# A change to a kernel

A Trainium2 kernel in Tile. Each change is traced through the code before it is run; then its result is given, and at the end why.

## The inputs

From the reference program:

~~~python
D_MODEL = 1024
BATCH = 1
SEQ = 512
DEPTH = 2
N_MIXERS = 3
ROPE_THETA = 500000.0
NORM_EPS = 1e-6
BLOCK = 128
NEG_INF = -1e30
SWA_HEADS = 16
SWA_KV_HEADS = 4
SWA_HEAD_DIM = D_MODEL // SWA_HEADS
SWA_GROUP = SWA_HEADS // SWA_KV_HEADS
SWA_WINDOW = 128
SWA_ROT = SWA_HEAD_DIM // 4
RWKV_HEAD_DIM = 64
RWKV_HEADS = D_MODEL // RWKV_HEAD_DIM
RWKV_DECAY_LORA = 64
RWKV_A_LORA = 64
RWKV_GATE_LORA = 160
RWKV_GN_EPS = 64e-5
MLA_HEADS = 16
MLA_NOPE = 64
MLA_ROPE = 32
MLA_V = 64
MLA_Q_LORA = 384
MLA_KV_LORA = 256
FFN_DIM = 2816
CONV_WIDTH = 3
F32 = jnp.float32
DEPTH_2 = 1
N_MEM = 256
A_HEADS = 4
A_HEAD_DIM = 64
A_V_DIM = 2 * A_HEAD_DIM
B_GROUPS = ((128, 1), (512, 4), (2048, 16))
B_HEADS_PER_GROUP = 4
B_HEAD_DIM = 128
C_HEADS = 4
C_HEAD_DIM = 128
N_BRANCHES = 3
BRANCH_WIDTH = 512
D_FF = -(-8 * D_MODEL // (3 * 256)) * 256
Q_BLOCK = 128
EPS = 1e-6
ALIBI_MAX_BIAS = 8.0
A_QK_COLS = A_HEADS * 2 * A_HEAD_DIM
A_V_COLS = A_HEADS * A_V_DIM
D_IN = sum(IN_SIZES)
def setup_inputs(seed=0):
    out = dict(first_inputs(seed))
    for name, value in second_inputs(seed + 1).items():
        if name != "x":
            out[name + "_2"] = value
    return out
def setup_inputs(seed=0):
    import zlib
    import numpy as np
    out = dict(_drawn_inputs(seed))
    spreads = {}
    factors = {'swa_q_gain': 6.419,
     'swa_k_gain': 5.587,
     'swa_sinks': 8.0,
     'rwkv_w1': 4.434,
     'rwkv_w2': 4.402,
     'rwkv_lnx_b': 7.229,
     'norm_mix_2': 4.928,
     'b_gate_2': 8.0,
     'a_q_norm_2': 8.0,
     'a_k_norm_2': 8.0,
     'a_lambda_q2_2': 44.368,
     'a_lambda_k2_2': 200.0,
     'a_subln_2': 29.43,
     'b_q_norm_2': 8.0,
     'b_k_norm_2': 8.0,
     'mem_norm_2': 8.0,
     'c_q_norm_2': 8.0,
     'c_k_norm_2': 8.0,
     'norm_ffn_2': 5.373}
    for name, (base, spread) in spreads.items():
        noise = np.random.default_rng([zlib.crc32(name.encode()), seed]).standard_normal(out[name].shape)
        drawn = base * np.exp(spread * noise) if base else spread * noise
        out[name] = __import__('jax').numpy.asarray(drawn.astype(out[name].dtype))
    for name, factor in factors.items():
        out[name] = (out[name] * factor).astype(out[name].dtype)
    return out
~~~

## The kernel

This version passes the check below. Parts that the changes do not touch are left out, as marked.

~~~python
from contextlib import ExitStack, contextmanager
import concourse.bass as bass
import concourse.tile as tile
import numpy as np
from concourse import mybir
F32 = mybir.dt.float32
F32R = mybir.dt.float32r
AF = mybir.ActivationFunctionType
ALU = mybir.AluOpType
AX = mybir.AxisListType
PSUM = bass.MemoryType.PSUM
P = 128
T = 512
D = 1024
KB = D // P
NT = T // P
FF = 2816
FB = FF // P
EPS = 1e-6
class Builder:
    def __init__(self, tc, ctx, ap, blocks=33):
        self.tc, self.nc, self.ap = tc, tc.nc, ap
        self.dp = ctx.enter_context(tc.tile_pool(name="drm", bufs=1, space=bass.MemoryType.DRAM))
        self.bp = ctx.enter_context(tc.tile_pool(name="blk", bufs=blocks))
        self.cp = ctx.enter_context(tc.tile_pool(name="cst", bufs=1))
        self.flip, self.dram, self.mem = 0, {}, None
    def blk(self, dt=F32, shape=None):
        return self.bp.tile(shape or [P, T], dt, name="b", tag="b")
    @contextmanager
    def phase(self, name, blocks, weights=True, **banks):
        self.nph = blocks
        with ExitStack() as st:
            def pool(tag, **kw):
                return st.enter_context(self.tc.tile_pool(name=name + tag, bufs=1, reuse_waits="tile", **kw))
            if weights:
                self.wp = pool("w")
            self.ph = pool("")
            if banks:
                st.enter_context(self.psum(name, **banks))
            yield
    @contextmanager
    def psum(self, name, **banks):
        self.banks = banks
        with self.tc.tile_pool(name=name + "p", bufs=1, reuse_waits="tile", space=PSUM) as self.pp:
            yield
    def pb(self, dt=F32):
        return self.ph.tile([P, T], dt, name="pb", tag="pb", bufs=self.nph)
    def lin(self):
        return self.bank("lin")
    def bank(self, tag):
        return self.pp.tile([P, T], F32, name=tag, tag=tag, bufs=self.banks[tag])
    def acc(self):
        return self.bank("acc")
    def att(self):
        return self.bank("att")
    def po(self):
        return self.bank("po")
    def sml(self, n, tag="s", bufs=None, dt=F32):
        return self.ph.tile([P, n], dt, name=tag, tag=f"{tag}{n}", bufs=bufs or 4)
    def const(self, name, dt=F32, pool=None):
        shape = list(self.ap[name].shape)
        t = (pool or self.cp).tile(shape, dt, name=name, tag=name)
        self.nc.sync.dma_start(out=t, in_=self.ap[name])
        return t
    def weights(self, src):
        nc = self.nc
        n = src.shape[-1]
        raw = self.wp.tile([P, 1024], F32, name="raw", tag="raw", bufs=4)
        nc.sync.dma_start(out=raw[:, :n], in_=src)
        wh = self.wp.tile([P, 1024], F32R, name="wh", tag="wh", bufs=2)
        wl = self.wp.tile([P, 1024], F32R, name="wl", tag="wl", bufs=2)
        nc.scalar.activation(wh[:, :n], raw[:, :n], AF.Copy)
        nc.vector.tensor_tensor(out=wl[:, :n], in0=raw[:, :n], in1=wh[:, :n].bitcast(F32), op=ALU.subtract)
        return wh, wl
    def split(self, src, h=None, l=None):
        nc = self.nc
        if h is None:
            h, l = self.blk(F32R), self.blk(F32R)
        nc.scalar.activation(h, src, AF.Copy)
        nc.vector.tensor_tensor(out=l, in0=src, in1=h.bitcast(F32), op=ALU.subtract)
        return h, l
    def mm3(self, ps, wh, wl, xh, xl, start, stop, shared=False):
        mm = self.nc.tensor.matmul
        mm(ps, lhsT=wh, rhs=xh, start=start, stop=False, skip_group_check=shared)
        mm(ps, lhsT=wh, rhs=xl, start=False, stop=False, skip_group_check=shared)
        mm(ps, lhsT=wl, rhs=xh, start=False, stop=stop, skip_group_check=shared)
    @staticmethod
    def end(steps):
        while True:
            try:
                next(steps)
            except StopIteration as stop:
                return stop.value
    def lin_block(self, src, hs, nt=T):
        return self.end(self.block_steps(src, hs, nt))
    def block_steps(self, src, hs, nt=T):
        kb = len(hs)
        ps = self.lin()
        for k0 in range(0, kb, 8):
            k1 = min(kb, k0 + 8)
            wh, wl = self.weights(src[:, k0 * P:k1 * P])
            for k in range(k0, k1):
                c = slice((k - k0) * P, (k - k0 + 1) * P)
                self.mm3(ps[:, :nt], wh[:, c], wl[:, c], hs[k][0], hs[k][1], k == 0, k == kb - 1)
                if k % 4 == 3:
                    yield
        return ps
    def lin_tok(self, src, hs, cols, nt=NT, t0=0):
        return self.end(self.tok_steps(src, hs, cols, nt, t0))
    def tok_steps(self, src, hs, cols, nt=NT, t0=0):
# ... lines 111 to 114 left out
        ps = [banks[t // per][:, t % per * cols:(t % per + 1) * cols] for t in range(nt)]
        for k0 in range(0, kb, step):
            k1 = min(kb, k0 + step)
            wh, wl = self.weights(src[:, k0 * cols:k1 * cols])
            for k in range(k0, k1):
                c = slice((k - k0) * cols, (k - k0 + 1) * cols)
                for t in range(nt):
                    s = slice((t0 + t) * P, (t0 + t + 1) * P)
                    self.mm3(ps[t], hs[k][0][:, s], hs[k][1][:, s], wh[:, c], wl[:, c], k == 0 and t % per == 0,
                             k == kb - 1, True)
                if k % 2:
                    yield
        return ps
    class Norm:
        def __init__(self, b, gain, parts=True):
            self.b, self.gain, self.hs, self.sum, self.parts = b, gain, [], None, parts
        def feed(self, x):
            b, nc = self.b, self.b.nc
            if self.parts:
# ... lines 134 to 137 left out
                nc.vector.scalar_tensor_tensor(out=l, in0=x, scalar=g, in1=h.bitcast(F32), op0=ALU.mult,
                                               op1=ALU.subtract)
                self.hs.append((h, l))
            sq = b.blk()
            nc.scalar.activation(sq, x, AF.Square)
# ... lines 143 to 148 left out
        def rows(self):
            b, nc = self.b, self.b.nc
            ps = b.acc()
            nc.tensor.matmul(ps, lhsT=b.ones, rhs=self.sum, start=True, stop=True)
            return b.rsqrt(ps, 1.0 / D, b.eps, b.blk())
        def cols(self):
            b, nc = self.b, self.b.nc
            ps = b.acc()
            for t in range(NT):
                nc.tensor.matmul(ps[:, t:t + 1], lhsT=self.sum[:, t * P:(t + 1) * P], rhs=b.ones[:, 0:1],
                                 start=True, stop=True)
            return b.rsqrt(ps[:, :NT], 1.0 / D, b.eps, b.sml(NT, "rc", 2))
    def rsqrt(self, src, scale, bias, out):
        self.nc.scalar.activation(out, src, AF.Ln, scale=scale, bias=bias)
        self.nc.scalar.activation(out, out, AF.Exp, scale=-0.5)
        return out
    def log_exp(self):
        self.tc.keep_in_program_order(self.nc.scalar.preload_act_table_set("natural_log_exp_and_others"))
    def evac(self, out, in_):
        self.flip ^= 1
        if self.flip:
            self.nc.scalar.activation(out, in_, AF.Copy)
        else:
            self.nc.vector.tensor_copy(out, in_)
    def setup(self):
        nc = self.nc
        self.ident = self.const("c_ident")
        self.ones = self.cp.tile([P, P], F32, name="ones", tag="ones")
        nc.vector.memset(self.ones, 1.0)
        self.epst = self.cp.tile([P, 1], F32, name="epst", tag="epst")
# ... lines 179 to 181 left out
        self.x = []
        for n in range(KB):
            t = self.blk()
            nc.sync.dma_start(out=t, in_=self.ap["xT"][:, n * T:(n + 1) * T])
            self.x.append(t)
    def v(self, name):
        o, n = VEC[name]
        return self.vec[:, o:o + n]
    def swa(self, norm):
        nc, ap = self.nc, self.ap
        self.log_exp()
        mask = self.const("c_swa_mask", pool=self.ph)
        rope = self.const("c_swa_rope", pool=self.ph)
        gain = self.const("r_swa", pool=self.ph)
        gq = self.ph.tile([P, 64], F32, name="gq", tag="gq")
# ... lines 197 to 199 left out
        nsink = self.ph.tile([P, 16], F32, name="nsink", tag="nsink")
        nc.vector.tensor_scalar(nsink, sinks, -1.0, None, op0=ALU.mult)
        kT = [self.ph.tile([P, 4, T], F32R, name=f"swa_k{i}", tag=f"swa_k{i}") for i in range(2)]
        vt = [self.ph.tile([P, 256], F32, name="v", tag="v", bufs=4) for _ in range(NT)]
        def begin(ps, t):
            raw = self.pb()
            nc.scalar.activation(raw[:, :256], ps, AF.Copy, scale=rc[:, t:t + 1])
            sq = self.pb()
            nc.scalar.activation(sq[:, :256], raw[:, :256], AF.Square)
            ss = self.sml(4, "ss", 6)
            nc.vector.tensor_reduce(ss, sq[:, :256].rearrange("p (h d) -> p h d", d=64), axis=AX.X, op=ALU.add)
            self.rsqrt(ss, 1.0 / 64, self.eps, ss)
            return raw, ss
        def heads(raw, ss, t, g):
# ... lines 214 to 225 left out
            return n3
        def keys(t, raw, ss):
            kn = heads(raw, ss, t, gk)[:, :, None, :].to_broadcast([P, 4, 2, 64])
            kd = [self.pb(F32R).rearrange("p (h two d) -> p h two d", two=2, d=64) for _ in range(2)]
            nc.scalar.activation(kd[0], kn, AF.Copy)
            nc.vector.tensor_tensor(out=kd[1], in0=kn, in1=kd[0].bitcast(F32), op=ALU.subtract)
            for i in range(2):
                ps = self.acc()
                for j in range(4):
                    nc.tensor.transpose(ps[:, j * P:(j + 1) * P], kd[i][:, j].rearrange("p two d -> p (two d)").bitcast(F32),
                                        self.ident)
                self.evac(kT[i][:, :, t * P:(t + 1) * P], ps.rearrange("p (h t) -> p h t", t=P))
        qT = {}
        def queries(g, t, raw, ss):
            qn = heads(raw, ss, t, gq)
            q = self.pb(F32R)
            q4 = q.rearrange("p (h two d) -> p h two d", two=2, d=64)
            nc.scalar.activation(q4[:, :, 0], qn, AF.Copy)
            nc.vector.tensor_tensor(out=q4[:, :, 1], in0=qn, in1=q4[:, :, 0].bitcast(F32), op=ALU.subtract)
            return g, t, q
        def stack(g, t, q):
            ps = self.acc()
            for j in range(4):
                nc.tensor.transpose(ps[:, j * P:(j + 1) * P], q[:, j * P:(j + 1) * P].bitcast(F32), self.ident)
            qT[g, t] = self.blk(F32R)
            self.evac(qT[g, t], ps)
        groups = [(i, kvh) for kvh in range(4) for i in range(NT)]
        def window(i):
            lo, hi = max(0, i - 1), min(NT, i + 2)
            return lo, hi - lo
        def scores(i, kvh):
            lo, nb = window(i)
            res = []
            for j in range(4):
                ps = self.att()
                for m in range(2):
                    nc.tensor.matmul(ps[:, :nb * P], lhsT=qT[kvh, i][:, j * P:(j + 1) * P],
                                     rhs=kT[m][:, kvh, lo * P:(lo + nb) * P], start=m == 0, stop=m == 1)
                res.append(ps)
            return res
        def softmax(i, kvh, ps):
# ... lines 267 to 271 left out
            for j in range(4):
                s = self.pb() if kvh < 2 else self.blk()
                nc.vector.tensor_tensor_reduce(out=s[:, :w], in0=ps[j][:, :w], in1=mk, scale=1.0, scalar=-3e38,
                                               op0=ALU.add, op1=ALU.max, accum_out=mx[:, j:j + 1])
                sc.append(s)
            neg = self.sml(4, "ng", 6)
            nc.vector.scalar_tensor_tensor(out=neg, in0=mx, scalar=-1.0, in1=nsink[:, 4 * kvh:4 * kvh + 4],
# ... lines 279 to 283 left out
            for j in range(4):
                nc.scalar.activation(sc[j][:, :w], sc[j][:, :w], AF.Exp, bias=neg[:, j:j + 1],
                                     accum_out=sm[:, j:j + 1])
            nc.vector.tensor_tensor(out=den, in0=den, in1=sm, op=ALU.add)
            nc.vector.reciprocal(den, den)
            return sc, den
        def turn(i, kvh, sc, den):
            lo, nb = window(i)
            pts = []
            for kb in range(nb):
                ps = self.acc()
                for j in range(4):
                    nc.tensor.transpose(ps[:, j * P:(j + 1) * P], sc[j][:, kb * P:(kb + 1) * P], self.ident)
                pt = self.pb()
                self.evac(pt, ps)
                pts.append(pt)
            return pts, den
        def values(i, kvh, pts, den):
# ... lines 302 to 313 left out
        def finish(i, kvh, ot):
            if i == 0:
                oT.extend((self.pb(F32R), self.pb(F32R)) for _ in range(2))
            ps = self.acc()
            for j in range(2):
                nc.tensor.transpose(ps[:, j * P:(j + 1) * P], ot[:, j * P:(j + 1) * P], self.ident)
            for j in range(2):
                h, l = oT[2 * kvh + j]
                c = slice(i * P, (i + 1) * P)
                nc.scalar.activation(h[:, c], ps[:, j * P:(j + 1) * P], AF.Copy)
                nc.vector.tensor_tensor(out=l[:, c], in0=ps[:, j * P:(j + 1) * P], in1=h[:, c].bitcast(F32),
                                        op=ALU.subtract)
        oT = []
        def project(part):
            nonlocal rc
            ps = yield from self.tok_steps(ap["swa_w"][part], norm.hs, 256)
            if part == 4:
                rc = norm.cols()
            if part == 5:
                for t in range(NT):
                    nc.scalar.activation(vt[t], ps[t], AF.Copy, scale=rc[:, t:t + 1])
            else:
                todo[part] = [(t, *begin(ps[t], t)) for t in range(NT)]
        def run(steps):
            for _ in steps:
                pass
        todo, rc = {}, None
        with self.psum("swa1", lin=2, att=3, acc=3):
            run(project(4))
            steps = project(5)
            for t in todo[4]:
                keys(*t)
                next(steps, None)
            run(steps)
            run(project(0))
            steps = project(1)
            for t in todo[0]:
                stack(*queries(0, *t))
                next(steps, None)
# ... lines 353 to 355 left out
            for n in range(len(groups) + stages[-1][0]):
# ... lines 357 to 364 left out
                if last:
                    stack(*last)
                last = queries(g + 1, *todo[g + 1][i]) if g < 3 else None
                for back, stage in stages:
                    m = n - back
# ... lines 370 to 374 left out
        return oT
    def project(self, src, hs, norm, perm=False):
        def order(t):
            return t.rearrange("p (i r) -> p r i", r=4) if perm else t
        for n in range(KB):
            ps = self.lin_block(src[n], hs)
            x = self.blk()
            self.nc.vector.tensor_tensor(out=x.rearrange("p (r i) -> p r i", r=4) if perm else x, in0=order(self.x[n]),
                                         in1=order(ps), op=ALU.add)
            self.x[n] = x
            if norm is not None:
                norm.feed(x)
    def rwkv_front(self, norm):
        nc, ap = self.nc, self.ap
        C = 64
        NC = T // C
        self.log_exp()
        rb = norm.rows()
        bones = self.const("c_rw_bones", pool=self.ph)
        rst = self.const("c_rw_rst", pool=self.ph)
        oka = self.ph.tile([P, KB], F32, name="oka", tag="oka")
        ka = self.v("k_a")
        nc.vector.tensor_scalar(oka, ka, -1.0, 1.0, op0=ALU.mult, op1=ALU.add)
        g = self.v("norm_tok1")
        mu = self.v("mu")
        hp, xx = [], []
        def mix(i, get=self.pb):
            hs = []
            for n in range(KB):
                if len(hp) == n:
                    h = self.ph.tile([P, T + 2], F32, name="h", tag="h", bufs=KB)
                    nc.gpsimd.memset(h[:, 0:1], 0.0)
                    nc.gpsimd.memset(h[:, T + 1:T + 2], 0.0)
                    nc.vector.scalar_tensor_tensor(out=h[:, 1:T + 1], in0=self.x[n], scalar=g[:, n:n + 1], in1=rb,
                                                   op0=ALU.mult, op1=ALU.mult)
                    s = self.ph.tile([P, T], F32, name="xx", tag="xx", bufs=KB)
                    nc.vector.tensor_tensor(out=s, in0=h[:, 0:T], in1=h[:, 2:T + 2], op=ALU.add)
                    nc.vector.scalar_tensor_tensor(out=s, in0=s, scalar=0.5, in1=h[:, 1:T + 1], op0=ALU.mult,
                                                   op1=ALU.subtract)
                    self.spill("x", n, self.x[n])
                    hp.append(h)
                    xx.append(s)
                m = self.blk()
                nc.vector.scalar_tensor_tensor(out=m, in0=xx[n], scalar=mu[:, i * KB + n:i * KB + n + 1],
                                               in1=hp[n][:, 1:T + 1], op0=ALU.mult, op1=ALU.add)
                hs.append(self.split(m, get(F32R), get(F32R)))
            return hs
        def block(name, p, hs, keep=True):
            t = self.blk()
            self.evac(t, self.lin_block(ap[f"rw_{name}"][p], hs))
            if keep:
                self.spill(name, p, t)
            return t
        def padded():
            return self.ph.tile([P, NC, C + 1], F32, name="cp", tag="cp", bufs=3)
        for _ in self.mem or self.memory():
            pass
        hs = mix(0)
        self.x = [None] * KB
        def first(i, name, j, func):
            ps = self.lin_block(ap[f"rw_{name}1"][j], low[i])
            if func is not None:
                t = self.blk()
                nc.scalar.activation(t, ps, func)
                ps = t
            return self.split(ps)
        low = {1: mix(1), 4: mix(4, self.blk)}
        for p in (0, 1, 2):
            block("r", p, hs)
        zw = first(1, "w", 0, AF.Tanh)
        low[5] = mix(5)
        for p in (3, 4):
            block("r", p, hs)
        sg = [first(5, "g", j, AF.Sigmoid) for j in range(2)]
        hk = mix(2)
        za = first(4, "a", 0, None)
        for p in (5, 6, 7):
            block("r", p, hs)
        hv = mix(3)
        def low_rank(p):
            col = slice(p, p + 1)
            a = []
            for d in range(2):
                wh, wl = self.weights(ap["rw_l2"][d][p])
                for i, (n, z) in enumerate((("w", zw), ("a", za))):
                    ps = self.lin()
                    self.mm3(ps, wh[:, i * P:(i + 1) * P], wl[:, i * P:(i + 1) * P], z[0], z[1], True, True)
                    bias = self.v(n + "0")[:, d * KB + p:d * KB + p + 1]
                    if i:
                        a.append(self.blk())
                        nc.scalar.activation(a[d], ps, AF.Sigmoid, bias=bias)
                    else:
                        t, cp = padded(), padded()
                        nc.vector.memset(t[:, :, 0:1], 0.0)
                        nc.scalar.activation(t[:, :, 1:], ps.rearrange("p (c t) -> p c t", t=C), AF.Sigmoid, bias=bias)
                        nc.vector.tensor_tensor_scan(out=cp.rearrange("p c t -> p (c t)"), data0=rst,
                                                     data1=t.rearrange("p c t -> p (c t)"), initial=0.0,
                                                     op0=ALU.mult, op1=ALU.add)
                        if d:
                            nc.vector.tensor_tensor(out=t, in0=cp[:, :, C:].to_broadcast([P, NC, C + 1]), in1=cp,
                                                    op=ALU.subtract)
                            cp = t
                        self.spill(f"c{d}", p, cp.rearrange("p c t -> p (c t)"))
            t = self.blk()
            self.evac(t, self.lin_block(ap["rw_g2"][p], sg))
            self.spill("g", p, t)
            k = block("k", p, hk, False)
            sq = self.blk()
            nc.scalar.activation(sq, k, AF.Square, scale=self.v("k_k")[:, col])
            ps = self.acc()
            nc.tensor.matmul(ps, lhsT=bones, rhs=sq, start=True, stop=True)
            nc.vector.tensor_scalar(sq, ps, 1e-24, None, op0=ALU.max)
            return k, sq, a
        def keys(p, k, sq, a):
            col = slice(p, p + 1)
            self.rsqrt(sq, 1.0, 0.0, sq)
            kk = self.blk()
            nc.vector.scalar_tensor_tensor(out=kk, in0=k, scalar=self.v("k_k")[:, col], in1=sq, op0=ALU.mult,
                                           op1=ALU.mult)
            self.spill("kk", p, kk)
            for d in range(2):
                b = self.blk()
                nc.vector.tensor_tensor(out=b, in0=kk, in1=a[d], op=ALU.mult)
                self.spill(f"b{d}", p, b)
                nc.scalar.activation(a[d], a[d], AF.Identity, scale=ka[:, col], bias=oka[:, col])
                nc.vector.tensor_tensor(out=a[d], in0=a[d], in1=k, op=ALU.mult)
                self.spill(f"k{d}", p, a[d])
            r = self.fetch("r", p)
            nc.vector.tensor_tensor(out=sq, in0=a[0], in1=a[1], op=ALU.add)
            nc.vector.scalar_tensor_tensor(out=r, in0=r, scalar=self.v("r_k")[:, col], in1=sq, op0=ALU.mult,
                                           op1=ALU.mult)
            ps = self.acc()
            nc.tensor.matmul(ps, lhsT=bones, rhs=r, start=True, stop=True)
            t = block("v", p, hv)
            nc.vector.tensor_tensor(out=r, in0=t, in1=ps, op=ALU.mult)
            self.spill("bonus", p, r)
        todo = []
        for p in range(0, KB, 2):
            done, todo = todo, [(n, *low_rank(n)) for n in (p, p + 1)]
            self.log_exp()
            for t in done:
                keys(*t)
        for t in todo:
            keys(*t)
    def spill(self, name, p, t):
        if name not in self.dram:
            self.dram[name] = self.dp.tile([KB, P, t.shape[-1]], F32, name=f"{name}d")
        self.nc.sync.dma_start(out=self.dram[name][p], in_=t)
    def fetch(self, name, p, t=None):
        t = self.blk() if t is None else t
        self.nc.sync.dma_start(out=t, in_=self.dram[name][p])
        return t
    def rwkv_scan(self):
        nc, ap = self.nc, self.ap
        C = 64
        NC = T // C
        CD = float(np.exp(-0.5))
        masks = self.const("c_rw_mask", pool=self.ph)
        bones = self.const("c_rw_bones", pool=self.ph)
        cent = self.const("c_rw_cent", pool=self.ph)
        gne = self.ph.tile([P, 1], F32, name="gne", tag="gne")
        nc.vector.memset(gne, 64e-5)
        self.log_exp()
        def c3(t):
            return t.rearrange("p (c t) -> p c t", t=C)
        def lane():
            return self.ph.tile([P, 32, 32], F32, name="lane", tag="lane", bufs=3)
        def prepare(p, q, at):
            kk, r = self.fetch("kk", p), self.fetch("r", p)
            res = []
            for d in range(2):
                e = self.ph.tile([P, NC, C + 1], F32, name="cp", tag="cp", bufs=3)
                self.fetch(f"c{d}", p, e.rearrange("p c t -> p (c t)"))
                b, k = (self.fetch(f"{n}{d}", p) for n in "bk")
                ei, ee = (e[:, :, 1:], e[:, :, :C]) if d == 0 else (e[:, :, :C], e[:, :, 1:])
                iv = self.pb()
                nc.scalar.activation(c3(iv), ei, AF.Exp, scale=CD)
                nc.scalar.activation(e, e, AF.Exp, scale=-CD)
                dc = self.ph.tile([P, NC], F32, name="dc", tag="dc", bufs=8)
                nc.vector.tensor_copy(dc, e[:, :, C if d == 0 else 0])
                ar = [self.pb(), self.pb()]
                bk = [self.pb(), self.pb()]
                ro, ao = (0, C) if d == 0 else (C, 0)
                def put(tiles, off, i0, i1, scalar=None):
                    for h in range(2):
                        o = tiles[h].rearrange("p (c x) -> p c x", x=2 * C)[:, :, off:off + C]
                        s = slice(h * 4, h * 4 + 4)
                        if scalar is None:
                            nc.vector.tensor_tensor(out=o, in0=i0[:, s], in1=i1[:, s], op=ALU.mult)
                        else:
                            nc.vector.scalar_tensor_tensor(out=o, in0=i0[:, s], scalar=scalar, in1=i1[:, s],
                                                           op0=ALU.mult, op1=ALU.mult)
# ... lines 567 to 570 left out
                for h in range(2):
                    ps = [self.acc() for j in range(2)]
                    for c in range(4):
                        s = slice(c * P, (c + 1) * P)
                        for j in range(2):
                            nc.tensor.matmul(ps[j][:, s], lhsT=bk[h][64 * j:64 * j + 64, s],
                                             rhs=ar[h][64 * j:64 * j + 64, s], start=True, stop=True)
                    for j in range(2):
                        nc.vector.tensor_tensor(
# ... lines 580 to 583 left out
                for h in range(2):
# ... lines 585 to 589 left out
                    nc.scalar.activation(t, ps, AF.Copy)
                    bt.append(t)
                res.append([ar, bt, None, dc])
            return res
        def values(res, v):
            uvs = [[], []]
            for h in range(2):
# ... lines 597 to 603 left out
                for d in range(2):
# ... lines 605 to 607 left out
                    nc.scalar.activation(t[vo:vo + C, :], ps[vo:vo + C, :], AF.Copy)
                    uvs[d].append(t)
            for d in range(2):
                res[d][2] = uvs[d]
        def invert(at):
            quads = [(1, 0), (1, 32), (0, 64), (0, 96)]
            lo, hi = slice(0, 64), slice(64, 128)
            X = lane()
# ... lines 616 to 618 left out
            L = lane()
            nc.vector.transpose(out=L[hi], in_=X[hi].rearrange("p m t -> p t m"))
            nc.vector.transpose(out=L[lo].rearrange("p i j -> p j i"), in_=X[lo].rearrange("p m t -> p t m"))
            X = lane()
            nc.vector.tensor_copy(X, L)
            nc.vector.memset(X.rearrange("p i j -> p (i j)")[:, 0:1024:33], 1.0)
            for j in range(1, 31):
                n = 31 - j
                tmp = self.ph.tile([P, 256], F32, name="tmp", tag="tmp", bufs=2)[:, :n * j].rearrange("p (n j) -> p n j", j=j)
# ... lines 628 to 635 left out
            E = lane()
# ... lines 637 to 640 left out
            for h in range(2):
                ps = self.bank("chn")
                for m in range(16):
                    for d in range(2):
                        a, b = spec[d]
                        nc.tensor.matmul(ps[b:b + 32, m * 32:(m + 1) * 32], lhsT=at[d][h][a:a + 32, m, b:b + 32],
                                         rhs=et[a:a + 32, h * 16 + m, :], start=True, stop=True)
                for d in range(2):
                    b = spec[d][1]
                    nc.scalar.activation(q[b:b + 32, h * 16:h * 16 + 16, :],
                                         ps[b:b + 32].rearrange("p (m x) -> p m x", x=32), AF.Copy)
            for h in range(2):
                ps = self.bank("chn")
                for m in range(16):
                    for d in range(2):
                        a, b = spec[d]
                        nc.tensor.matmul(ps[a:a + 32, m * 32:(m + 1) * 32], lhsT=q[b:b + 32, h * 16 + m, :],
                                         rhs=E[b:b + 32, h * 16 + m, :], start=True, stop=True)
                for d in range(2):
                    a, b = spec[d]
# ... lines 661 to 664 left out
        def chain(g, prep, at):
            st, ys = {}, []
            for q in range(2):
                values(prep[q], self.fetch("v", 2 * g + q))
                ys.append(self.bank("yt"))
                for d in range(2):
                    s = self.ph.tile([P, P], F32, name="st", tag="st", bufs=8)
# ... lines 672 to 674 left out
            rows = [(slice(0, C), slice(C, P)), (slice(C, P), slice(0, C))]
            def mm(out, lhsT, rhs, start=False):
                nc.tensor.matmul(out, lhsT=lhsT, rhs=rhs, start=start, stop=True, skip_group_check=True)
            def copy(q, out, in_, scale=None):
                if q == 0:
                    nc.scalar.activation(out, in_, AF.Copy, scale=1.0 if scale is None else scale)
                elif scale is None:
                    nc.vector.tensor_copy(out, in_)
                else:
                    nc.vector.tensor_scalar(out, in_, scale, None, op0=ALU.mult)
            def before(step, q):
                b = self.bank("chn")
                ops = []
                for d in range(2):
                    ar, bt, uv, dc = prep[q][d]
                    c = step if d == 0 else NC - 1 - step
                    h, c4 = c // 4, c % 4
                    ops.append((ar[h][:, c4 * P:c4 * P + P], bt[h][:, c4 * P:c4 * P + P],
                                uv[h][:, c4 * P:c4 * P + P], dc[:, c:c + 1], st[q, d],
                                [at[d][h][:, (q * 2 + j) * 4 + c4] for j in range(2)],
# ... lines 695 to 700 left out
            for step in range(NC):
                last = step == NC - 1
                nxt = []
                for q in range(2):
# ... lines 705 to 711 left out
                    w = self.ph.tile([P, P], F32, name="w", tag="w", bufs=4)
# ... lines 713 to 721 left out
                    if not last:
# ... lines 723 to 725 left out
                        for ar, bt, uv, dc, s, m, y, n, rr, aa in ops:
                            copy(q, s, n, dc)
                        nxt.append(before(step + 1, q))
                    for d, (ar, bt, uv, dc, s, m, y, n, rr, aa) in enumerate(ops):
                        for j in range(2):
# ... lines 731 to 733 left out
        def finish(p, y):
            col = slice(p, p + 1)
            g, v = self.fetch("g", p), self.fetch("bonus", p)
            yt, sq = self.blk(), self.blk()
            nc.scalar.activation(yt, y, AF.Copy)
            ps = self.acc()
            nc.tensor.matmul(ps, lhsT=cent, rhs=yt, start=True, stop=True)
            nc.scalar.activation(yt, ps, AF.Copy)
            nc.scalar.activation(sq, yt, AF.Square)
            ps = self.acc()
            nc.tensor.matmul(ps, lhsT=bones, rhs=sq, start=True, stop=True)
            self.rsqrt(ps, 1.0 / 64, gne, sq)
            nc.vector.tensor_tensor(out=yt, in0=yt, in1=sq, op=ALU.mult)
            nc.scalar.activation(yt, yt, AF.Identity, scale=self.v("lnx_w")[:, col], bias=self.v("lnx_b")[:, col])
            nc.vector.tensor_tensor(out=yt, in0=yt, in1=v, op=ALU.add)
            nc.vector.tensor_tensor(out=yt, in0=yt, in1=g, op=ALU.mult)
            self.spill("z", p, yt)
        ats, prep = {}, {}
        def ready(g, q):
            if q == 0:
                ats[g] = [[self.ph.tile([P, 16, P], F32, name="at", tag="at", bufs=8) for h in range(2)]
                          for d in range(2)]
            prep[g, q] = prepare(2 * g + q, q, ats[g])
# ... lines 757 to 767 left out
    def rwkv_out(self, norm):
        zs = [self.split(self.fetch("z", n), self.pb(F32R), self.pb(F32R)) for n in range(KB)]
        self.x = [self.fetch("x", n) for n in range(KB)]
        self.project(self.ap["rw_o"], zs, norm)
    def conv_ffn(self, i, norm):
        nc, ap = self.nc, self.ap
        self.log_exp()
        rb = norm.rows()
        gs = []
        cw = self.v(f"conv{i}")
        def conv(ps, n):
            u = self.ph.tile([P, T + 2], F32, name="u", tag="u", bufs=3)
            nc.gpsimd.memset(u[:, 0:1], 0.0)
            nc.gpsimd.memset(u[:, T + 1:T + 2], 0.0)
            nc.vector.tensor_tensor(out=u[:, 1:T + 1], in0=ps, in1=rb, op=ALU.mult)
            a = self.blk()
            o = 4 * n
            nc.scalar.activation(a, u[:, 0:T], AF.Identity, scale=cw[:, o:o + 1], bias=cw[:, o + 3:o + 4])
            for s in (1, 2):
                nc.vector.scalar_tensor_tensor(out=a, in0=u[:, s:s + T], scalar=cw[:, o + s:o + s + 1], in1=a,
                                               op0=ALU.mult, op1=ALU.add)
            return a
        for n in range(FB):
            ga = conv(self.lin_block(ap[f"ffn_up{i}"][n], norm.hs), n)
            va = conv(self.lin_block(ap[f"ffn_up{i}"][FB + n], norm.hs), FB + n)
            nc.scalar.activation(ga, ga, AF.Silu)
            nc.vector.tensor_tensor(out=va, in0=va, in1=ga, op=ALU.mult)
            gs.append(self.split(va, self.pb(F32R), self.pb(F32R)))
        return gs
    def head_norm(self, ps, rows, ones, dim, gain, out, n=T):
        self.norm_end(*self.norm_begin(ps, rows, n), ones, dim, gain, out, n)
        return out
    def norm_begin(self, ps, rows, n=T):
        nc = self.nc
        raw = self.blk()
        nc.vector.tensor_tensor(out=raw[:, :n], in0=ps, in1=rows[:, :n], op=ALU.mult)
        sq = self.blk()
        nc.scalar.activation(sq[:, :n], raw[:, :n], AF.Square)
        return raw, sq
    def norm_end(self, raw, sq, ones, dim, gain, out, n=T):
        nc = self.nc
        p2 = self.acc()
        nc.tensor.matmul(p2[:, :n], lhsT=ones, rhs=sq[:, :n], start=True, stop=True)
        self.rsqrt(p2[:, :n], 1.0 / dim, self.eps, sq[:, :n])
        halves = [(out, slice(0, P))] if not isinstance(out, list) else list(zip(out, (slice(0, 64), slice(64, P))))
        for t, c in halves:
            nc.vector.scalar_tensor_tensor(out=t[c], in0=raw[c, :n], scalar=gain[c], in1=sq[c, :n], op0=ALU.mult,
                                           op1=ALU.mult)
    def memory(self):
        nc, ap = self.nc, self.ap
        N = 256
        g = self.v("mem_norm")
        hs, total = [], None
        for n in range(0, KB, 2):
            raw = self.blk()
            nc.sync.dma_start(out=raw, in_=ap["memT"][:, n * N:(n + 2) * N])
# ... lines 824 to 830 left out
            for j in range(2):
                c = slice(j * N, (j + 1) * N)
                nc.scalar.activation(h[:, c], raw[:, c], AF.Copy, scale=g[:, n + j:n + j + 1])
                nc.vector.scalar_tensor_tensor(out=l[:, c], in0=raw[:, c], scalar=g[:, n + j:n + j + 1],
                                               in1=h[:, c].bitcast(F32), op0=ALU.mult, op1=ALU.subtract)
                hs.append((h[:, c], l[:, c]))
        ps = self.acc()
        for j in range(2):
# ... lines 839 to 841 left out
        ps = self.acc()
# ... lines 843 to 846 left out
        cols = self.rsqrt(ps[:, :2], 1.0 / D, self.eps, self.cp.tile([P, 2], F32, name="mcols", tag="mcols"))
        yield
        for h in range(4):
            ps = self.lin_block(ap["mem_k"][h], hs, N)
            if h % 2 == 0:
                k = self.blk()
# ... lines 853 to 888 left out
    def turn(self, parts):
        res = []
        for b0 in range(0, len(parts), 4):
            ps = self.acc()
            some = parts[b0:b0 + 4]
            for j, p in enumerate(some):
                self.nc.tensor.transpose(ps[:, j * P:(j + 1) * P], p, self.ident)
            t = self.pb()
            self.evac(t[:, :len(some) * P], ps[:, :len(some) * P])
            res += [t[:, j * P:(j + 1) * P] for j in range(len(some))]
        return res
    def weigh(self, pts, vs):
        ps = self.acc()[:, :P]
        for b, (p, v) in enumerate(zip(pts, vs)):
            self.nc.tensor.matmul(ps, lhsT=p, rhs=v, start=b == 0, stop=b == len(vs) - 1)
        return ps
    def pipeline(self, units, stages, beside, per):
        got = {}
        for n in range(len(units) + stages[-1][0]):
            for back, stage in stages:
                m = n - back
                if 0 <= m < len(units):
                    got[m] = stage(*units[m], *(got.pop(m, None) or ()))
            for _ in range(per):
                next(beside, None)
    def mixers(self, norm):
# ... lines 915 to 917 left out
        hs = norm.hs
        bones = self.const("c_rw_bones", pool=self.ph)
        row = self.const("r_b2", pool=self.ph)
        gq = self.ph.tile([P, 3], F32, name="gq2", tag="gq2")
# ... lines 922 to 924 left out
        lam = self.ph.tile([P, 4], F32, name="lam", tag="lam")
        junk = self.ph.tile([P, 64], F32, name="junk", tag="junk")
# ... lines 927 to 934 left out
        sub = self.ph.tile([P, 1], F32, name="sub", tag="sub")
# ... lines 936 to 938 left out
        def some():
            return [self.pb() for _ in range(4)]
        def project(outs, name, n0, ones, dim, gain):
            last = None
            for n, out in enumerate(outs):
                ps = yield from self.block_steps(ap[name][n0 + n], hs)
                raw, sq = self.norm_begin(ps, rows)
                if last:
                    self.norm_end(*last)
                last = raw, sq, ones, dim, gain, out
            yield
            self.norm_end(*last)
        def emit(g, o, r, gain=None):
            ps = self.acc()
            for h in range(4):
                nc.tensor.transpose(ps[:, h * P:(h + 1) * P], o[:, h * P:(h + 1) * P], self.ident)
            for h in range(4):
                nc.scalar.activation(outs[g][h][:, r * P:(r + 1) * P], ps[:, h * P:(h + 1) * P], AF.Copy,
                                     scale=1.0 if gain is None else gain)
        def b4(t):
            return t[:, :, None].to_broadcast([P, 4, P])
        def h4(t):
            return t.rearrange("p (h d) -> p h d", d=P)
        def token_major(o, r, h, pts, den, vs):
            nc.scalar.activation(o[r][:, h * P:(h + 1) * P], self.weigh(pts, vs), AF.Copy, scale=den)
# ... lines 964 to 970 left out
        def first():
            yield from project(aq, "w_aq", 0, bones, 64, gq[:, 0:1])
            yield from project(ak, "w_ak", 0, bones, 64, self.v("a_k"))
            for c in range(2):
                v = yield from self.tok_steps(ap["w_av"][c], hs, 256)
                for t in range(NT):
                    nc.scalar.activation(av[t][:, c * 256:(c + 1) * 256], v[t], AF.Copy, scale=cols[:, t:t + 1])
        def scores_c(r, h):
            ps = self.att()
            nc.tensor.matmul(ps[:, :256], lhsT=cq[h][:, r * P:(r + 1) * P],
                             rhs=ck[h // 2][:, h % 2 * 256:h % 2 * 256 + 256], start=True, stop=True)
            p = self.pb()
            den = self.softmax([(ps[:, :256], None, p[:, :256])])
            nc.vector.reciprocal(den, den)
            return p, den
        def turn_c(r, h, p, den):
            return self.turn([p[:, 0:P], p[:, P:2 * P]]), den
        def values_c(r, h, pts, den):
            if h == 0:
                o[r] = self.pb()
            token_major(o, r, h, pts, den, [cv[t][:, h * P:h * P + P] for t in range(2)])
            return ()
        def emit_c(r, h):
            if h == 3:
                emit(2, o.pop(r), r)
# ... lines 996 to 999 left out
        def windows(h, w):
            q, k, vs = w[h] = [[self.pb() for _ in range(n)] for n in (3, 3, 4)]
            yield from project(q, "w_bq", 3 * h, self.ones, 128, gq[:, 1:2])
            yield from project(k, "w_bk", 3 * h, self.ones, 128, self.v("b_k"))
            for t2 in range(2):
                v = yield from self.tok_steps(ap["w_bv"][h], hs, 384, 2, 2 * t2)
                for t in range(2):
                    nc.scalar.activation(vs[2 * t2 + t][:, :384], v[t], AF.Copy, scale=cols[:, 2 * t2 + t:2 * t2 + t + 1])
        def scores_a(r, h):
            bias = self.pb()
            nc.sync.dma_start(out=bias, in_=ap["c_a_bias"][r, h])
            pr, sums = [], []
            for c in range(2):
                ps = self.att()
                nc.tensor.matmul(ps, lhsT=aq[h][c][:, r * P:(r + 1) * P], rhs=ak[h], start=True, stop=True)
                p = self.pb()
                sums.append(self.softmax([(ps, bias, p)]))
                pr.append(p)
            return pr, sums
        def turn_a(r, h, pr, sums):
            den, f = self.sml(1, "dn", 6), self.sml(1, "f", 4)
            nc.vector.reciprocal(den, sums[0])
            nc.vector.reciprocal(f, sums[1])
            nc.vector.tensor_tensor(out=f, in0=f, in1=sums[0], op=ALU.mult)
            nc.vector.tensor_tensor(out=f, in0=f, in1=nlam, op=ALU.mult)
            nc.vector.scalar_tensor_tensor(out=pr[0], in0=pr[1], scalar=f, in1=pr[0], op0=ALU.mult, op1=ALU.add)
            return self.turn([pr[0][:, j * P:(j + 1) * P] for j in range(4)]), den
        def values_a(r, h, pts, den):
            if h == 0:
                o[r] = self.pb()
            token_major(o, r, h, pts, den, [av[t][:, h * P:(h + 1) * P] for t in range(NT)])
            if h == 3:
                sq = self.pb()
                nc.scalar.activation(sq, o[r], AF.Square)
                ss = self.sml(4, "sb", 3)
                nc.vector.tensor_reduce(ss, h4(sq), axis=AX.X, op=ALU.add)
                self.rsqrt(ss, 1.0 / P, self.eps, ss)
                nc.vector.tensor_tensor(out=h4(o[r]), in0=h4(o[r]), in1=b4(ss), op=ALU.mult)
            return ()
        def emit_a(r, h):
            if h == 3:
                emit(0, o.pop(r), r, sub[:, 0:1])
# ... lines 1042 to 1061 left out
        def turn_b(h, r, e0, e1, den):
            return self.turn([e0[:, j * P:(j + 1) * P] for j in range(4)] + [e1[:, 0:P], e1[:, P:2 * P]]), den
        def values_b(h, r, pts, den):
            vs = w[h][2]
            o = self.ph.tile([P, P], F32, name="bo", tag="bo", bufs=3)
            ps = self.weigh(pts, [vs[t][:, 0:P] for t in range(NT)] + [vs[r][:, P:2 * P], vs[r][:, 2 * P:3 * P]])
            nc.scalar.activation(o, ps, AF.Copy, scale=den)
            return (o,)
        def emit_b(h, r, o):
            ps = self.acc()
            nc.tensor.transpose(ps[:, :P], o, self.ident)
            self.evac(outs[1][h][:, r * P:(r + 1) * P], ps[:, :P])
# ... lines 1074 to 1122 left out
VEC = {}
def _pack_fm(w):
    k, n = w.shape
    return np.ascontiguousarray(w.reshape(k // P, P, n // P, P).transpose(2, 1, 0, 3).reshape(n // P, P, k))
def _pack_tok(w, cols):
    k, n = w.shape
    return np.ascontiguousarray(w.reshape(k // P, P, n // cols, cols).transpose(2, 1, 0, 3).reshape(n // cols, P, -1))
def _fm(v):
    return v.reshape(-1, P).T
def _pack(inp):
# ... lines 1133 to 1137 left out
    def add(name, arr):
        VEC[name] = (sum(x.shape[1] for x in vec), arr.shape[1])
        vec.append(arr)
# ... lines 1141 to 1172 left out
    o["c_rw_rst"] = np.tile((np.arange(T // 64 * 65) % 65 != 0).astype(np.float32)[None], (P, 1))
    for n in ("mem_norm", "norm_mix", "norm_ffn", "b_gate"):
        add(n, _fm(a[n + "_2"][0]))
    for n in ("a_q", "a_k"):
        add(n, _fm(np.tile(a[n + "_norm_2"][0], 2)))
# ... lines 1178 to 1186 left out
    def by_head(w):
        return w.reshape(D, 3, 4, P).transpose(0, 2, 1, 3).reshape(D, -1)
# ... lines 1189 to 1191 left out
    o["r_b2"] = np.tile(np.concatenate([a[f"a_lambda_{n}_2"][0] for n in ("q1", "k1", "q2", "k2")])[None], (P, 1))
# ... lines 1193 to 1206 left out
    bias = np.empty((4, 4, P, 768), np.float32)
# ... lines 1208 to 1217 left out
    o["r_swa"] = np.tile(r[None], (P, 1))
# ... lines 1219 to 1229 left out
    def gain(i):
        names = {"f": "norm_ch0", "g": "norm_ch1", "b": "norm_mix", "h": "norm_ffn", "a": "norm_tok0", "r": "norm_tok1"}
        if i >= len(stages):
            return None
        return b.Norm(b, b.v(names[stages[i]]), parts=stages[i] != "r")
# ... lines 1235 to 1272 left out
def kernel(**inputs):
# ... lines 1274 to 1277 left out
    ap = {k: nc.dram_tensor(f"in_{k}", v.shape, F32, kind="ExternalInput").ap() for k, v in arrays.items()}
    out = nc.dram_tensor("out_x", (P, KB * T), F32, kind="ExternalOutput").ap()
# ... lines 1280 to 1286 left out
~~~

## The check

Each version is built for the chip and then run in the instruction-level simulator with its race detector on. The run must end, and the outputs must be finite and agree with the reference within bounds. A version can fail by a data race, a semaphore race, a deadlock, NaN or inf, wrong values, a read of memory that it has not written, or a refusal by the build. The simulator fills memory that was never written with NaN and refuses most reads of bytes that still belong to an earlier tile. Tile gives a tile its slot at its first write; tiles of one tag take their slots in the order in which the code first writes them, while other ready work may be reordered; a deadlock over slots is found when the kernel is built.

## Change 1, to the kernel above

~~~diff
--- before.py
+++ after.py
@@ -419,8 +419,8 @@
                                                in1=hp[n][:, 1:T + 1], op0=ALU.mult, op1=ALU.add)
                 hs.append(self.split(m, get(F32R), get(F32R)))
             return hs
-        def block(name, p, hs, keep=True):
-            t = self.blk()
+        def block(name, p, hs, keep=True, get=self.blk):
+            t = get()
             self.evac(t, self.lin_block(ap[f"rw_{name}"][p], hs))
             if keep:
                 self.spill(name, p, t)
@@ -450,10 +450,9 @@
         za = first(4, "a", 0, None)
         for p in (5, 6, 7):
             block("r", p, hs)
-        hv = mix(3)
+        hv = mix(3, self.blk)
         def low_rank(p):
             col = slice(p, p + 1)
-            a = []
             for d in range(2):
                 wh, wl = self.weights(ap["rw_l2"][d][p])
                 for i, (n, z) in enumerate((("w", zw), ("a", za))):
@@ -461,8 +460,9 @@
                     self.mm3(ps, wh[:, i * P:(i + 1) * P], wl[:, i * P:(i + 1) * P], z[0], z[1], True, True)
                     bias = self.v(n + "0")[:, d * KB + p:d * KB + p + 1]
                     if i:
-                        a.append(self.blk())
-                        nc.scalar.activation(a[d], ps, AF.Sigmoid, bias=bias)
+                        t = self.blk()
+                        nc.scalar.activation(t, ps, AF.Sigmoid, bias=bias)
+                        self.spill(f"a{d}", p, t)
                     else:
                         t, cp = padded(), padded()
                         nc.vector.memset(t[:, :, 0:1], 0.0)
@@ -475,18 +475,19 @@
                                                     op=ALU.subtract)
                             cp = t
                         self.spill(f"c{d}", p, cp.rearrange("p c t -> p (c t)"))
-            t = self.blk()
-            self.evac(t, self.lin_block(ap["rw_g2"][p], sg))
-            self.spill("g", p, t)
-            k = block("k", p, hk, False)
-            sq = self.blk()
+            k = block("k", p, hk, False, self.pb)
+            sq = self.pb()
             nc.scalar.activation(sq, k, AF.Square, scale=self.v("k_k")[:, col])
             ps = self.acc()
             nc.tensor.matmul(ps, lhsT=bones, rhs=sq, start=True, stop=True)
             nc.vector.tensor_scalar(sq, ps, 1e-24, None, op0=ALU.max)
-            return k, sq, a
-        def keys(p, k, sq, a):
+            return k, sq
+        def keys(p, k, sq):
             col = slice(p, p + 1)
+            a = [self.fetch(f"a{d}", p) for d in range(2)]
+            t = self.blk()
+            self.evac(t, self.lin_block(ap["rw_g2"][p], sg))
+            self.spill("g", p, t)
             self.rsqrt(sq, 1.0, 0.0, sq)
             kk = self.blk()
             nc.vector.scalar_tensor_tensor(out=kk, in0=k, scalar=self.v("k_k")[:, col], in1=sq, op0=ALU.mult,
@@ -508,14 +509,10 @@
             t = block("v", p, hv)
             nc.vector.tensor_tensor(out=r, in0=t, in1=ps, op=ALU.mult)
             self.spill("bonus", p, r)
-        todo = []
-        for p in range(0, KB, 2):
-            done, todo = todo, [(n, *low_rank(n)) for n in (p, p + 1)]
-            self.log_exp()
-            for t in done:
-                keys(*t)
-        for t in todo:
-            keys(*t)
+        todo = [low_rank(p) for p in range(KB)]
+        self.log_exp()
+        for p in range(KB):
+            keys(p, *todo[p])
     def spill(self, name, p, t):
         if name not in self.dram:
             self.dram[name] = self.dp.tile([KB, P, t.shape[-1]], F32, name=f"{name}d")
~~~

### Trace

1. The diff, hunk by hunk.
 - `block(..., get=self.blk)`: the destination tile comes from tag `b` by default, or from `pb` when asked.
 - `hv = mix(3, self.blk)`: 16 F32R tiles move from `pb` to `b`.
 - `a` list removed from `low_rank`; each Sigmoid output is a `b` tile spilled to new DRAM names `a0`, `a1`.
 - The `rw_g2` product moves to `keys`; `k` and `sq` become `pb` tiles; the return is `k, sq`.
 - `keys` fetches `a`, then computes and spills `g`.
 - The two-at-a-time driver becomes all eight `low_rank` calls, one `log_exp`, then eight `keys`.

2. Names and signatures. `todo = [low_rank(p) ...]` holds pairs; `keys(p, *todo[p])` passes p, k, sq, matching `def keys(p, k, sq)`. `block("k", p, hk, False, self.pb)` fills `keep=False, get=self.pb`. The default `get=self.blk` is bound when `block` is defined and takes no argument. `mix` calls `get(F32R)`, and `blk(self, dt=F32, ...)` accepts that; `mix(4, self.blk)` is the same call form. `sg` and `hv` exist before `keys` runs. Shapes stay [128, 512].

3. Does `pb` hold the new `k`/`sq`? The phase's block count is set in omitted lines, so a lower bound comes from the working version. `hs = mix(0)` gives 8 × 2 = 16 tiles, needed until `block("r", 7)`. `mix(1)` adds 16. The `r` blocks 3 to 7 write `lin` tiles after `first(1, ...)` in code order, and `first(1)` reads all of `low[1]`. So 32 `pb` tiles are live together in code order, and the count is likely at least 32.
 After the change, `mix(5)` takes the 16 slots of `low[1]`, and `hk = mix(2)` takes those of `low[5]`, whose last readers are the two `sg` products. After `r` block 7, `mix(0)`'s 16 are free, and `hv` no longer asks for any. In `low_rank`: p=0 takes 2 (18 live with `hk`), p=3 brings 8 (24 live), p=7 brings 16 (32 live). `hk` is read through p=7's `k` product, and `sq` of p=7 is the sixteenth tile. The total 16 + 16 = 32 fits with none to spare.

4. Is there then a cycle at the full pool? After p=7's `sq` no further `pb` tile is requested in the function, since `keys` draws only from `blk`. Nothing in `low_rank` waits on a `keys` call: `a` goes out through a spill, so its tile is released by the DMA. The oldest unfinished instruction in code order always finds a slot, because tiles of a tag are written in that order and the code-order count never exceeds 32. No cycle appears here.

5. Tag `b`, 33 slots by default. An unknown number of tiles held by `memory` lies in omitted lines, so old and new peaks in this region are compared.
 Old peak, third trip of the driver: `zw` 2, `sg` 4, `za` 2 = 8; `done` two entries of `k, sq, a0, a1` = 8; `todo` likewise 8; then `kk` and one `b` = 2. Total 26.
 New, in `mix(3)`: `low[4]`'s last reader is `za`'s product, earlier in code. So 8 + 16 for `hv` + `m` = 25.
 New, in `low_rank`: 24 + one Sigmoid tile = 25 on every trip.
 New, in `keys`: `zw` and `za` have no readers after `low_rank(7)`, leaving `sg` 4 + `hv` 16 = 20. With `a0`, `a1`, `kk`, `b` that is 24; the `g` tile is released after its spill, and `r` and the `v` tile come when `kk` and `b` are done.
 25 is below 26, so whatever else is held still fits.

6. Who writes `a0`/`a1` before the fetch? `self.spill(f"a{d}", p, t)` creates `self.dram["a0"]` as [8, 128, 512] at p=0 and writes row p; `a = [self.fetch(f"a{d}", p) for d in range(2)]` reads row p. All eight rows are written before `keys(0)`. Ordering matters here, because the Trainium skill's DMA page warns that two DMAs on the same queue are not ordered and a reader must wait for the full completion count. The DRAM object is a pool tile, so Tile records the write and the read on it and makes that wait, as it does for `r`, which is spilled by `block("r", ...)` and fetched in `keys`. Among printed spills the names are x, r, c0, c1, g, kk, b0, b1, k0, k1, v, bonus and z, so there is no collision. The omitted part of `memory` might spill under some name; nothing printed shows `a0` there.

7. Does `t` get confused between its roles in `low_rank`? For d=0, i=0, `t, cp = padded(), padded()` and `c0` is spilled from `cp`; then i=1 rebinds `t` to a `b` tile and spills it at once. For d=1, `cp = t` is set and spilled before the rebinding. Each spill names its own tile. Tag `cp` still has 3 slots and 2 requested per d, with the previous pair released by spill and last read.

8. In-place update of the fetched `a[d]`. In `keys`, `b = kk * a[d]` reads it first, then Identity with `scale=ka, bias=oka` overwrites it, then it is multiplied by `k` and spilled as `k{d}`. That spill targets another DRAM tile, so rows of `a{d}` are not altered. `sq` is read by `rsqrt` and by `kk` before `out=sq` gets `a[0] + a[1]`. The arithmetic is the old one, fp32 through DRAM without a cast.

9. `g` now spilled in `keys`. Its printed reader is `finish` in `rwkv_scan`, `self.fetch("g", p)`, which follows. All eight `keys` calls write a row each, so no row is left unwritten.

10. PSUM. `low_rank` draws four `lin` tiles and one for `k`, then one `acc`; `keys` draws `lin` for g, `acc`, `lin` for v. Each is evacuated by Scalar or Vector before the next reuse in code order. Three-pass groups keep `start` on the first product. No bank outlives its call, so accumulating eight `low_rank` calls holds no bank.

11. Activation tables. `low_rank` uses Sigmoid, Square and Copy; `keys` uses Ln, Exp, Identity and Copy. Could a Ln run under the sigmoid set now that only one `log_exp` remains? The old driver also had Sigmoid after a preload, at `low_rank(2)` to `low_rank(7)`. The Trainium skill's ScalarE page says a back-end pass puts a load before every activation that needs one. The preload affects time, not the result.

12. Legality. The new copies to `pb` are Scalar or Vector reads of PSUM into SBUF; the new DMAs are SBUF to DRAM and back on the sync queue, with no PSUM or cast. The 16 `hv` tiles are written as F32R by `split` just as `low[4]` was.

13. Weighing. The riskiest new access is the set of sixteen `k`/`sq` tiles that must coexist with `hk`; it closes on `hv = mix(3, self.blk)`, which leaves exactly `mix(0)`'s sixteen slots. Next is the DRAM round trip of `a`, closed by the spill for every p before the first fetch on a tracked tile. Residual doubt rests on omitted lines, chiefly an unseen use of a name such as `a0`. The forecast is that the version passes.

Verdict before the run: it passes the check (chance of passing: 91 in 100).

### Result

The version passed the check.

## Why change 1 passed

A near version deadlocked:

~~~text
DeadlockException: Deadlock detected!
Tile pb_6697 (needed by I-6729, InstActivation from kernel.py::170) is waiting for a slot of tag 'pb' (without tag= or offset=, a tile's tag is its name) of pool 'rw1' (bufs=32); all of that tag's slots are held by pb_6415, pb_6416, pb_6421, pb_6422, pb_6427, pb_6428, pb_6433, pb_6434, pb_6439, pb_6440, pb_6445, pb_6446, pb_6451, pb_6452, pb_6457, pb_6458, pb_6600, pb_6601, pb_6606, pb_6607, pb_6612, pb_6613, pb_6618, pb_6619, pb_6624, pb_6625, pb_6630, pb_6631, pb_6636, pb_6637, pb_6642, pb_6643.
[cut]
~~~

From that version to this one:

~~~diff
--- before.py
+++ after.py
@@ -451,5 +451,5 @@
         for p in (5, 6, 7):
             block("r", p, hs)
-        hv = mix(3)
+        hv = mix(3, self.blk)
         def low_rank(p):
             col = slice(p, p + 1)
~~~

The tightest place is tag `pb`, which the near version's message shows has 32 slots in pool `rw1`. `hk = mix(2)` holds 16 of them until the `k` product of p=7, and the new `k = block("k", p, hk, False, self.pb)` and `sq = self.pb()` take two more per p: sixteen over `todo = [low_rank(p) for p in range(KB)]`, all kept until `keys`. The two of p=7 are first written after that product, so 16 + 14 = 30 are live together in code order, and even 16 + 16 = 32 would fit. `hv = mix(3, self.blk)` makes this possible by leaving the slots of `mix(0)` free.

The near version differs only there. With `hv = mix(3)`, the 32 holders in its message are two runs of eight pairs, likely `hk` (pb_6415 to pb_6458) and `hv` (pb_6600 to pb_6643). No `k` or `sq` is among them, so pb_6697, wanted by an InstActivation, is likely the first `k`, written by `evac`. `hv` is last read in `keys`, coded after all eight `low_rank` calls, and `hk` is freed only after p=7; those products need `lin` banks, which the `k` products waiting for their `evac` keep, so no slot can come free.

The check's statement on Tile slots and the message show the rule: a tile waits at its first write while all of its tag's slots are held; here a slot comes free when an earlier holder's last reader is done. In tag `b` the move costs a peak of 25 where the old driver reached 26.

The trace in hindsight. The forecast was right. Step 3 decided it: it counted the live `pb` tiles against 32 slots and noted that `hv` no longer takes any; step 13 named the same line. Its lower bound of 32 is the exact size, as "bufs=32" shows. Two slips. Steps 3 and 13 let all sixteen `k` and `sq` tiles coexist with `hk`, but those of p=7 are first written after the product that last reads `hk`, so the count there in code order is 30, with two slots to spare. And step 11 says "only one `log_exp` remains", but `rwkv_front` keeps two, one at its top and one before `keys`; the conclusion does not depend on it. Step 5 compared peaks because what `memory` holds is left out, and step 6 left open an unseen use of a name such as `a0`. The pass settles both doubts for the simulator, with nothing said about the chip.

To carry over. When a change runs all producers before all consumers and keeps their results in a fixed-size tag, count those results together with the operands that the producers still read and every operand still to be read in the later loop. If the sum exceeds its slots and the reads that would free a slot depend on the writes that wait for one, directly or through another tag's slots (in the near version the `lin` banks), something has to leave the tag: an operand read only there, as `hv` here, or results that are spilled and fetched back, as `a` is here, unless the tag gets more slots or the order is changed.
